# A change to a kernel

A Trainium2 kernel in raw Bass. Each change is traced through the code before it is run; then its result is given, and at the end why.

## The inputs

From the reference program:

~~~python
D_MODEL = 1024
BATCH = 1
SEQ = 128
DEPTH = 2
DEC_BATCH = 1
DEC_SEQ = 512
PAST_LEN = 128
GRID_W = 64
POOL_WINDOWS = (2, 4, 8, 16)
POOL_GROUP = 128
POOL_WIDTH = POOL_GROUP * len(POOL_WINDOWS)
N_HEADS = 8
QK_NOPE = 64
QK_ROPE = 32
QK_HEAD = QK_NOPE + QK_ROPE
V_HEAD = 64
Q_RANK = 384
KV_RANK = 256
ATTN_WIDTH = N_HEADS * V_HEAD
MIX_WIDTH = POOL_WIDTH + ATTN_WIDTH
IN_WIDTH = POOL_WIDTH + Q_RANK + KV_RANK + QK_ROPE
N_EXPERTS = 16
N_GROUPS = 4
EXPERTS_PER_GROUP = N_EXPERTS // N_GROUPS
TOP_K = 2
D_EXPERT = 256
ROPE_BASE = 10000.0
EPS = 1e-6
Q_BLOCK = 128
kernel_name = 'hybrid_pool_mla_moe_diffusion_step'
_drawn_inputs = setup_inputs
def setup_inputs(seed: int = 0) -> dict:
    key = jax.random.key(seed)
    ks = jax.random.split(key, 32)
    def nrm(k, shape, s):
        return jax.random.normal(k, shape, jnp.float32) * s
    def gain(k, shape):
        return 1.0 + 0.05 * jax.random.normal(k, shape, jnp.float32)
    return {
        'x_prompt': nrm(ks[0], (BATCH, SEQ, D_MODEL), 1.0),
        'x_sample': nrm(ks[1], (DEC_BATCH, DEC_SEQ, D_MODEL), 1.0),
        'cache_ckv': nrm(ks[2], (DEC_BATCH, DEPTH, PAST_LEN, KV_RANK), 1.0),
        'cache_krope': nrm(ks[3], (DEC_BATCH, DEPTH, PAST_LEN, QK_ROPE), 1.0),
        'c': nrm(ks[4], (DEC_BATCH, D_MODEL), 1.0),
        'c_ctx': nrm(ks[5], (D_MODEL,), 1.0),
        'ada_w': nrm(ks[6], (DEPTH, D_MODEL, 6 * D_MODEL), 0.5 * D_MODEL ** -0.5),
        'ada_b': nrm(ks[7], (DEPTH, 6 * D_MODEL), 0.02),
        'norm1_g': gain(ks[8], (DEPTH, D_MODEL)),
        'norm2_g': gain(ks[9], (DEPTH, D_MODEL)),
        'w_in': nrm(ks[10], (DEPTH, D_MODEL, IN_WIDTH), D_MODEL ** -0.5),
        'pool_w': nrm(ks[11], (DEPTH, len(POOL_WINDOWS), POOL_GROUP, POOL_GROUP), POOL_GROUP ** -0.5),
        'pool_scale': gain(ks[12], (DEPTH, POOL_WIDTH)),
        'q_a_norm_g': gain(ks[13], (DEPTH, Q_RANK)),
        'w_uq': nrm(ks[14], (DEPTH, Q_RANK, N_HEADS * QK_HEAD), Q_RANK ** -0.5),
        'kv_a_norm_g': gain(ks[15], (DEPTH, KV_RANK)),
        'w_ukv': nrm(ks[16], (DEPTH, KV_RANK, N_HEADS * (QK_NOPE + V_HEAD)), KV_RANK ** -0.5),
        'q_norm_g': gain(ks[17], (DEPTH, QK_HEAD)),
        'k_norm_g': gain(ks[18], (DEPTH, QK_HEAD)),
        'w_out': nrm(ks[19], (DEPTH, MIX_WIDTH, D_MODEL), MIX_WIDTH ** -0.5),
        'router_w': nrm(ks[20], (D_MODEL, N_EXPERTS), D_MODEL ** -0.5),
        'router_b': nrm(ks[21], (N_EXPERTS,), 0.01),
        'w_gate': nrm(ks[22], (DEPTH, N_EXPERTS, D_MODEL, D_EXPERT), D_MODEL ** -0.5),
        'w_up': nrm(ks[23], (DEPTH, N_EXPERTS, D_MODEL, D_EXPERT), D_MODEL ** -0.5),
        'w_down': nrm(ks[24], (DEPTH, N_EXPERTS, D_EXPERT, D_MODEL), D_EXPERT ** -0.5),
    }
def setup_inputs(seed=0):
    import zlib
    import numpy as np
    out = dict(_drawn_inputs(seed))
    spreads = {}
    factors = {'cache_ckv': 2.916,
     'cache_krope': 5.507,
     'q_a_norm_g': 6.488,
     'q_norm_g': 8.0,
     'k_norm_g': 8.0}
    for name, (base, spread) in spreads.items():
        noise = np.random.default_rng([zlib.crc32(name.encode()), seed]).standard_normal(out[name].shape)
        drawn = base * np.exp(spread * noise) if base else spread * noise
        out[name] = jnp.asarray(drawn.astype(out[name].dtype))
    for name, factor in factors.items():
        out[name] = (out[name] * factor).astype(out[name].dtype)
    return out
~~~

## The kernel

This version passes the check below. Parts that the changes do not touch are left out, as marked.

~~~python
from contextlib import ExitStack
import numpy as np
import concourse.bass as bass
from concourse import mybir
F32 = mybir.dt.float32
F16 = mybir.dt.float16
I32 = mybir.dt.int32
U32 = mybir.dt.uint32
ALU = mybir.AluOpType
ACT = mybir.ActivationFunctionType
AX = mybir.AxisListType
P = 128
DEPTH = 2
D = 1024
DC = D // P
SEQ, DEC = 128, 512
NT = (SEQ + DEC) // P
NTOK = NT * P
GRID_W = 64
# ... lines 20 to 23 left out
NOPE, ROPE, VH = 64, 32, 64
QH = NOPE + ROPE
QR, KVR = 384, 256
QC, KC = QR // P, KVR // P
INW = POOLW + QR + KVR + ROPE
NE, EG, GE = 16, 4, 4
# ... lines 30 to 37 left out
HALF = 512
CH = 32
NSTEP = 19
TILES = [(c_ * CH, CH) for c_ in range(P // CH)]
QUEUE = [0, 1, 1, 2]
FIRST_CHUNKS = P // CH
NSTEP_MIN = 2 * NTOK // P
NCHUNK = FIRST_CHUNKS * NSTEP
# ... lines 46 to 49 left out
FIXED = ((0, 0, 1, 1), (0, 1, 2, 2))
NFIXED = len(FIXED)
# ... lines 52 to 78 left out
GROUPS = [(0, 0), (0, 1), (0, 2), (1, 0), (1, 1), (1, 2)]
# ... lines 80 to 91 left out
def constants():
# ... lines 93 to 110 left out
    row = np.repeat(np.arange(rows), GRID_W).astype(np.float32)
# ... lines 112 to 122 left out
    put("edge", np.tile(edge.reshape(1, -1), (P, 1)))
    i = np.arange(P)
    def half(name, a):
        full = np.zeros((P, a.shape[1] + a.shape[1] % 2), np.float16)
        full[:, :a.shape[1]] = a
        put(name, full.view(np.float32))
    half("upto", i[:, None] <= i[None, :])
    half("ones16", np.ones((P, P)))
    half("row", np.tile(i[None, :] + 1, (P, 1)))
    half("step", np.tile(np.arange(NSTEP)[None], (P, 1)))
# ... lines 133 to 139 stand in the diff
    least[NFIX::2, 1] = -1
    half("least", np.tile(least.reshape(1, -1), (P, 1)))
    put("fix", np.tile(np.float32([[0, 64, 64, 128, 96, 128, 64, 64, 0, 32, 32, 64]]), (P, 1)))
    put("mhalf", np.full((P, 8), -0.5, np.float32))
    return np.concatenate(cols, 1), at
def step_kernel(nc, x_prompt, x_sample, cache_ckv, cache_krope, c, c_ctx, ada_w, ada_b, norm1_g, norm2_g, w_in, pool_w,
                pool_scale, q_a_norm_g, w_uq, kv_a_norm_g, w_ukv, q_norm_g, k_norm_g, w_out, router_w, router_b,
                w_gate, w_up, w_down, consts, y_prompt, y_sample, new_ckv, new_krope, const_at):
    es = ExitStack()
    with es:
# ... lines 150 to 158 left out
        bias_s = sb("bias_s", [P, HALF])
        condT = sb("condT", [P, DC, 32])
# ... lines 161 to 190 left out
        fin_s = sb("fin", [P, NE + 1], I32)
# ... lines 192 to 194 left out
        def k16(name):
            return k_(name).bitcast(F16)
        ident = k_("ident")
        def view(t, lo, shape):
            n = int(np.prod(shape))
            v = t[:, lo:lo + n]
            if len(shape) == 2:
                return v.rearrange("p (a b) -> p a b", b=shape[1])
            if len(shape) == 3:
                return v.rearrange("p (a b c) -> p a b c", b=shape[1], c=shape[2])
            return v
# ... lines 206 to 248 left out
        flat = actT[:, :, :].rearrange("p a b -> p (a b)")
# ... lines 250 to 253 left out
        gate = at(37504, 2, D)
# ... lines 255 to 261 left out
        fin, n_more_s = fin_s[:, 0:NE], fin_s[:, NE:NE + 1]
# ... lines 263 to 277 left out
        gsc = view(big, rt + 960, (NT, EG))
        gcmp8 = view(big, rt + 980, (NT, EG, 2 * EG))
        best = view(big, rt + 1140, (NT, EG))
        gts = view(bias_s, 80, (NT, NE))
        den = view(bias_s, 160, (NT,))
        hot = view(bias_s, 170, (2, NT, NE))
        slot1 = view(bias_s, 330, (NT, NE))
        pick = view(bias_s, 410, (2, NT))
        least = view(big, rt + 160, (NE, NTOK // CH))
# ... lines 287 to 294 stand in the diff
        start_m = big[:, rt + 1740:rt + 1740 + NE + 1].bitcast(U32)
        at_one = view(big, rt + 1760, (NE,))
        at_two = view(big, rt + 1780, (NE + 1,))
        single = view(big, rt + 1800, (NE + 1,))
        shift = view(big, rt + 1820, (NE,))
        tail = view(big, rt + 1840, (NE,))
        shift2 = view(big, rt + 1860, (NE,))
        head = view(big, rt + 2040, (NE,))
        in_tail = view(big, rt + 1880, (NT, NE))
# ... lines 304 to 312 left out
        onep = big[:, rt + 2840:rt + 3480].bitcast(F16).rearrange("p (j n) -> p j n", n=P)
        oneb = big[:, rt + 3480:rt + 3480 + 2 * NT * NSTEP // 2].bitcast(F16).rearrange("p (j n) -> p j n", n=NSTEP)
# ... lines 315 to 352 left out
        bank = [es.enter_context(nc.psum_tensor(f"bank{i}", [P, HALF], F32)) for i in range(4, 8)]
        pair = [es.enter_context(nc.psum_tensor(f"pair{i}", [P, 2 * HALF], F32)) for i in range(2)]
        tb4, tb5, o6, a7 = bank
# ... lines 356 to 359 left out
        def early_bank(t):
            return ([pair[t % 4][:, n * HALF:(n + 1) * HALF] for n in range(2)] if t % 4 < 2 else
                    ([tb4[:, :], tb5[:, :]] if t == 2 else [o6[:, :], a7[:, :]]))
        def score_bank(un):
            return pair[(un + 1) % 2]
        pos_f = a7[:, 320:320 + (NT_FIRST + 1) * NE].rearrange("p (t e) -> p t e", e=NE)
# ... lines 366 to 378 stand in the diff
        ld_ada = [sem(f"ld_ada{i}") for i in range(4)]
        ld_bias, ld_gn1 = sem("ld_bias"), sem("ld_gn1")
        ld_winp, ld_small, ld_uq, ld_ukv = (sem(n) for n in ("ld_winp", "ld_small", "ld_uq", "ld_ukv"))
        ld_win = [sem("ld_win0"), sem("ld_win1")]
        ld_wo = [sem("ld_wo0"), sem("ld_wo1")]
        ld_gate, ld_sg = sem("ld_gate"), sem("ld_sg")
        ada_used, ada_mm, ada_ev, ada_col, ada_cs = (sem(n) for n in ("ada_used", "ada_mm", "ada_ev", "ada_col", "ada_cs"))
        mod_st = sem("mod_st")
# ... lines 387 to 393 left out
        cond_t, cond_s, start_d = sem("cond_t"), sem("cond_s"), sem("start_d")
        per_layer = {}
        def lsem(name, count):
            per_layer[name] = (sem(name), count)
# ... lines 398 to 403 left out
        r_pe1, r_idx = lsem("r_pe1", 3), lsem("r_idx", 3)
# ... lines 405 to 424 left out
        r_slot, r_fin, h_gain = lsem("r_slot", 1), lsem("r_fin", 1), lsem("h_gain", 1)
# ... lines 426 to 438 left out
        def _(sp):
            L = lambda s: passed(s, l)
            l = 0
            def load_bias(gi):
                layer, g = GROUPS[gi]
                sp.wait_ge(start_d, 1)
                if gi > 0:
                    sp.wait_ge(ada_ev, gi)
# ... lines 447 to 452 stand in the diff
            def load_layer(l, expert_done):
                vw = lay[l]
# ... lines 455 to 492 left out
            sp.dma_start(ident, consts[:, 0:P]).then_inc(ld_cond, 16)
            for k in range(1, DC):
                if k == 2:
                    sp.dma_start(x[:, 0, :], x_prompt[0]).then_inc(ld_first[1], 16)
                    sp.dma_start(cst[:, P:], consts[:, P:]).then_inc(ld_cst, 16)
# ... lines 498 to 502 left out
            sp.dma_start(rb[:, :], router_b.rearrange("(a e) -> a e", a=1).broadcast_to([P, NE])).then_inc(ld_route, 16)
            rest = y_rows[NSTEP_MIN * P:, :].rearrange("(t p) (a n) -> p t a n", p=P, n=P)
            sp.wait_ge(ld_cond, 16 * 4)
            for t in range(NSTEP - NSTEP_MIN):
                sp.dma_start(rest[:, t], ident.unsqueeze(1).broadcast_to([P, DC, P])).then_inc(y_fill, 16)
            for l in range(DEPTH):
                def load_ada(gi, k):
                    sp.wait_ge(ada_used, gi * DC + k - 3)
                    sp.dma_start(ada_ring[k % 4], ada_rows(gi, k)).then_inc(ld_ada[k % 4], 16)
                def rows_out(gi):
                    layer, g = GROUPS[gi]
# ... lines 514 to 525 stand in the diff
                if l == 0:
                    sp.wait_ge(ada_cs, 1)
                    sp.dma_start(gn1[:, :], norm1_g[1].rearrange("(k p) -> p k", p=P), allow_slow_non_contiguous=True)\
                      .then_inc(ld_gn1, 16)
                for n, gi in enumerate(LAYER_GROUPS[l]):
                    for k in range(4):
                        if n == 0 and k == 2:
                            sp.wait_ge(in_mm, L(in_mm) + NT + NG)
                        load_ada(gi, k)
                    if n > 0:
                        rows_out(gi - 1)
                    load_bias(gi)
                    for k in range(4, DC):
                        load_ada(gi, k)
                sp.wait_ge(pool_d, L(pool_d) + NG)
                sp.dma_start(vw.pw[:, :, :], pool_w[l].rearrange("g p n -> p g n")).then_inc(ld_pw, 16)
                for h in range(2):
                    if h == 1:
                        sp.wait_ge(ada_used, LAYER_GROUPS[l][-1] * DC + DC)
# ... lines 545 to 556 stand in the diff
                def load_gate(e):
                    if e >= RING:
                        steps = sp.value_load(fin[0:1, e - RING:e - RING + 1], min_val=1, max_val=NSTEP)
# ... lines 560 to 586 left out
                spread(vw.S, 3 * l + 1, D, ld_sg)
                sp.wait_ge(pool_d, L(pool_d) + NG)
                sp.wait_ge(pool_mm, L(pool_mm) + NG)
                load_expert(1)
                sp.wait_ge(op_mm, L(op_mm) + 2 * NT - 1)
# ... lines 592 to 598 stand in the diff
                load_up(3, None)
                sp.wait_ge(r_pt, L(r_pt) + NT)
                load_down(2, None)
# ... lines 602 to 609 left out
                sp.wait_ge(r_fin, L(r_fin) + 1)
# ... lines 611 to 615 left out
            for t in range(NT):
                dst = y_prompt[0] if t == 0 else y_sample[0, (t - 1) * P:t * P, :]
                if t < NT - 1:
                    sp.wait_ge(c_x, done + t + 1)
                    sp.dma_start(dst, x[:, t, :]).then_inc(out_done, 16)
                else:
                    sp.wait_ge(e_y, 2 * DEPTH + 1)
                    sp.dma_start(dst[:, 0:HALF], x[:, t, 0:HALF]).then_inc(out_done, 16)
                    sp.wait_ge(c_x, done + t + 1)
                    sp.dma_start(dst[:, HALF:D], x[:, t, HALF:D]).then_inc(out_done, 16)
            sp.wait_ge(out_done, (DEPTH + NT + 1) * 16)
        @block.tensor
        def _(pe):
            mm, tr = nc.tensor.matmul, nc.tensor.transpose
            L = lambda s: passed(s, l)
            l = 0
# ... lines 632 to 637 stand in the diff
                        pe.wait_ge(ld_first[k // 2], 48 if k == 2 else 32)
                    w = first_w[k]
                else:
                    pe.wait_ge(ld_ada[k % 4], ((gi - 1) * (DC // 4) + k // 4 + 1) * 16)
                    w = ada_ring[k % 4]
                    if k == 0:
                        pe.wait_ge(ada_ev, gi)
# ... lines 645 to 655 left out
                if k == DC - 1:
                    pe.wait_ge(ada_used, gi * DC + DC)
                    pe.sem_inc(ada_mm, 1)
            def ada_columns(gi):
                pe.wait_ge(ada_ev, gi + 1)
# ... lines 661 to 666 left out
            def early_rows(l):
                pe.wait_ge(e_tc, early_of(l + 1))
                for t in EARLY[l]:
                    if t == 4:
                        pe.wait_ge(c_x, passed(c_x, l) + 1)
                    for n in range(2):
                        dst, cols = early_bank(t)[n], slice(n * HALF, (n + 1) * HALF)
# ... lines 674 to 680 left out
                for t in DIAG[l]:
                    pe.wait_ge(c_in[t][1], (l + 1) * 32)
                    for n in range(2):
                        mm(early_bank(t)[n], diag_e[t], early_rows_of(l, t, 1)[:, n * HALF:(n + 1) * HALF], start=False, stop=True,
                           skip_group_check=True).then_inc(e_mm, 1)
            for k in range(6):
                ada_step(0, k)
            for l in range(DEPTH):
# ... lines 689 to 719 left out
                def in_part(t, part):
# ... lines 721 to 727 left out
                    if t == 0:
                        pe.wait_ge(ld_win[part], (l + 1) * 16)
                    lo, n, to = ((0, QR, 0), (QR, KVR + ROPE, HALF))[part]
# ... lines 731 to 840 left out
                def scores(un):
# ... lines 842 to 851 left out
                    dst = score_bank(un)
# ... lines 853 to 855 left out
                def turn_prob(un):
# ... lines 857 to 862 left out
                    for k in range(NLK):
                        if k == 3 and un > 0:
                            pe.wait_ge(s_ptb, L(s_ptb) + un)
                        dst = tb4[:, k * P:(k + 1) * P] if k < 3 else tb5[:, (k - 3) * P:(k - 2) * P]
                        m = tr(dst, prob[un % 4][:, k, :], ident)
                    m.then_inc(s_pt, 1)
                def weigh(g):
# ... lines 870 to 879 left out
                    hp, half = divmod(g, 2)
# ... lines 881 to 889 left out
                def ada_columns2(i):
                    gi = groups[i]
                    pe.wait_ge(ada_ev, gi + 1)
                    for k in range(4):
                        m = mm(a7[:, 8 * k:8 * k + 8], part_s[:, k * P:(k + 1) * P], k_("sel"), start=True, stop=True,
                               skip_group_check=True)
# ... lines 896 to 924 left out
                def turn_x(j):
# ... lines 926 to 935 left out
                    for k in range(4):
                        dst = (tb4, tb5)[k // 2 if j == 2 * NT - 1 else j % 2]
                        m = tr(dst[:, k * P:(k + 1) * P], x[:, t, (4 * n + k) * P:(4 * n + k + 1) * P], ident)
                    m.then_inc(xt_mm, 1)
                def part_logits(t, n):
# ... lines 941 to 945 left out
                    for i in range(4):
                        m = mm(o6[32 * i:32 * i + 32, (t % 4) * P:(t % 4 + 1) * P], rw32[:, 4 * n + i, :],
                               vw.xT[t % 2][:, 4 * n + i, :], start=(n == 0), stop=(n == 1), tile_position=(0, 32 * i),
                               skip_group_check=True)
                    if n == 1:
                        m.then_inc(r_pt, 1)
                def sum_logits(t):
# ... lines 953 to 957 left out
                    c2 = ctx_of(t)
                    mm(logits(t), part_l[t % 2], k_("pick")[:, c2 * NE:(c2 + 1) * NE], start=True, stop=True,
                       skip_group_check=True).then_inc(r_mm, 1)
# ... lines 961 to 969 left out
                def first_rows():
# ... lines 971 to 974 left out
                    m.then_inc(r_pe1, 1)
# ... lines 976 to 978 left out
                else:
                    pe.wait_ge(ada_ev, len(GROUPS))
# ... lines 981 to 984 left out
                for j in range(2 * NT):
# ... lines 986 to 990 left out
                    dst = pair[t % 2][:, n * HALF:(n + 1) * HALF]
# ... lines 992 to 1020 left out
                def all_places():
                    pe.wait_ge(r_mask, L(r_mask) + 2)
                    mm(pos_all[:, 0:NT, :], k16("upto"), mask16[:, :, :], start=True, stop=False, skip_group_check=True)
                    for i in range(NT):
                        after = NT - i
                        m = mm(pos_all[:, i + 1:i + 1 + after, :], k16("ones16"),
                               mask16[:, i, :].unsqueeze(1).broadcast_to([P, after, NE]), start=False, stop=(i == NT - 1),
                               skip_group_check=True)
                    m.then_inc(r_tot, 1)
                def second_rows():
                    pe.wait_ge(r_one, L(r_one) + 2)
                    for t in range(NT):
                        m = mm(rows_g, list_g[t], k16("token")[:, t:t + 1], start=(t == 0), stop=(t == NT - 1))
                    m.then_inc(r_pe1, 1)
                def list_rows():
# ... lines 1036 to 1043 stand in the diff
                    for k in ks:
                        m = tr(pair[0][:, k * P:(k + 1) * P], by_k(rows)[:, k, :], ident)
                    return m
# ... lines 1047 to 1060 left out
                def fixed_weights(n, i):
                    if i % 2 == 0:
                        pe.wait_ge((ld_wg, ld_wu, ld_wd)[i // 2], landed(l, max(FIXED[n])))
                    return lambda c, lo, cols: at(6144 * slot_of(FIXED[n][c]) + i * PIECE + lo, cols)
                def gate_up(i, weights, between=None):
                    dst = (tb4, tb5)[i // 2]
                    for k in range(4 * (i % 2), 4 * (i % 2) + 4):
                        if between and k % 4 == 2:
                            between()
                        for c, (lo, m_) in enumerate(TILES):
                            m = mm(dst[lo:lo + m_, 0:DE], xgT[:, k, lo:lo + m_], weights(c, k % 4 * DE, DE),
                                   start=(k == 0), stop=(k == DC - 1), tile_position=(0, lo), skip_group_check=True)
                    m.then_inc(used, 1)
                def down(n, k, weights):
                    pe.wait_ge(b_atc, n * 2 + (k + 1))
                    for j in range(2):
                        for c, (lo, m_) in enumerate(TILES):
                            m = mm(pair[1][lo:lo + m_, j * HALF:(j + 1) * HALF], acT[:, k, lo:lo + m_],
                                   weights(c, j * HALF, HALF), start=(k == 0), stop=(k == 1), tile_position=(0, lo),
                                   skip_group_check=True)
                    m.then_inc(used, 1)
                def turn_act(n, k):
                    pe.wait_ge(b_act, n * 2 + (k + 1))
                    tr((o6, a7)[k][:, 0:P], act_n[:, k * P:(k + 1) * P], ident).then_inc(b_at, 1)
# ... lines 1085 to 1116 left out
                gate_up(0, fixed_weights(0, 0))
                gate_up(1, fixed_weights(0, 1), all_places)
                gate_up(2, fixed_weights(0, 2))
                second_rows()
                gate_up(3, fixed_weights(0, 3))
                fixed_rest(0)
# ... lines 1123 to 1130 stand in the diff
                pe.wait_ge(r_slot, L(r_slot) + 1)
                pe.wait_ge(r_fin, L(r_fin) + 1)
                n_more = pe.value_load(n_more_s[0:1, 0:1], min_val=NSTEP_MIN - 1, max_val=NSTEP - 1)
# ... lines 1134 to 1137 left out
                with pe.Fori(NFIXED, n_more) as i:
# ... lines 1139 to 1141 left out
                for t in EARLY[l]:
                    tr(pair[0][:, t * P:(t + 1) * P], hot_e[t], ident).then_inc(b_t, 1)
            early_rows(DEPTH - 1)
        @block.scalar
        def _(act):
# ... lines 1147 to 1150 left out
            f(condT[:, :, 0:2], a7[:, 0:16].rearrange("p (c k) -> p k c", k=DC), ACT.Silu).then_inc(cond_s, 1)
            f(gn1[:, :], a7[:, 16:24], ACT.Copy).then_inc(cond_s, 1)
# ... lines 1153 to 1162 left out
            for l in range(DEPTH):
                vw = lay[l]
                def evac_h(t):
# ... lines 1166 to 1168 left out
                    c2 = ctx_of(t)
# ... lines 1170 to 1181 left out
                def evac_heads(dst, tile, kind, n):
                    act.wait_ge(t_mm, L(t_mm) + TURN_AT[l][kind, n] + 1)
# ... lines 1184 to 1359 left out
                def rows_copies(n):
                    rows_copy(n)
                    f(xgT[:, 4:8, :], pair[0][:, HALF:2 * HALF].rearrange("p (k n) -> p k n", n=P), ACT.Copy).then_inc(b_td, 1)
# ... lines 1363 to 1367 left out
                def part_copy_w(n, part, i):
                    land, slot = part
                    if i % 2 == 0:
                        act.wait_ge((ld_wg, ld_wu, ld_wd)[i // 2], land)
                    if n is not NFIXED or i > 2:
                        act.wait_ge(used, used_at(n, i - 3))
                    f(parts[1][i % 3], slot[:, i * PIECE:(i + 1) * PIECE], ACT.Copy).then_inc(w_a, 1)
                def activation(n):
                    act.wait_ge(used, used_at(n, 1))
                    f(sil, tb4[:, 0:DE], ACT.Silu).then_inc(b_sil, 1)
                def act_turned(n):
                    for k in range(2):
                        act.wait_ge(b_at, n * 2 + (k + 1))
                        f(acT[:, k, :], (o6, a7)[k][:, 0:P], ACT.Copy).then_inc(b_atc, 1)
# ... lines 1382 to 1384 left out
                def fixed_step(n):
                    activation(n)
                    act_turned(n)
                    rows_copies(n + 2)
# ... lines 1389 to 1417 left out
                act.sem_inc(w_a, NFIXED * NPIECES - 1)
                rows_copies(1)
# ... lines 1420 to 1431 stand in the diff
                    part = step(n, part, False)
                with act.Fori(NSTEP_MIN - 2, n_more) as i:
# ... lines 1434 to 1436 left out
        def _(pool):
            tt, ts = nc.gpsimd.tensor_tensor, nc.gpsimd.tensor_scalar
# ... lines 1439 to 1441 left out
            for l in range(DEPTH):
                vw = lay[l]
                def link(ins):
                    ins.then_inc(pl, 1)
                    chain[0] += 1
                    pool.wait_ge(pl, chain[0])
# ... lines 1448 to 1456 left out
                def rope_key(j):
# ... lines 1458 to 1467 left out
                    a, c2 = rope_t[:, 0, :], rope_t[:, 1, :]
# ... lines 1469 to 1474 left out
                    tt(krr[:, kt, hr:ROPE], krr[:, kt, hr:ROPE], c2[:, hr:ROPE], ALU.add).then_inc(krr_s, 1)
# ... lines 1476 to 1482 left out
                def pool_group(g):
# ... lines 1484 to 1487 left out
                    for lv in range(1, g + 1):
                        r, lo = 1 << (lv - 1), 1 << lv
# ... lines 1490 to 1561 left out
                pool.wait_ge(r_fin, L(r_fin) + 1)
# ... lines 1563 to 1595 left out
                            rows(vw.comb[2 * t + w], slot_i, t, w)
        @block.vector
        def _(ve):
# ... lines 1599 to 1604 stand in the diff
            def link(ins):
                ins.then_inc(dv, 1)
                chain[0] += 1
                ve.wait_ge(dv, chain[0])
# ... lines 1609 to 1619 left out
            def add_last(l, t):
# ... lines 1621 to 1623 left out
                    m = v.tensor_tensor(x[:, t, cols], x[:, t, cols], early_bank(t)[n], ALU.add)
                    if l + 1 == DEPTH and t == NT - 1 and n == 0:
                        m.then_inc(e_y, 1)
# ... lines 1627 to 1640 stand in the diff
                ve.wait_ge(ada_col, layer + 1)
                if layer == 0:
                    ve.wait_ge(cond_s, 2)
                else:
                    ve.wait_ge(ld_gn1, 16 * layer)
                src = a7[:, 0:32].rearrange("p (k j c) -> p k j c", j=4, c=2)
# ... lines 1647 to 1652 left out
            def bc(a, n):
                return a.unsqueeze(2).broadcast_to([P, a.shape[1], n])
            for l in range(DEPTH):
# ... lines 1656 to 1662 left out
                def norm2(t):
# ... lines 1664 to 1666 left out
                    c2 = ctx_of(t)
# ... lines 1668 to 1673 left out
                    v.tensor_tensor(h2, h2, vw.S[:, c2, :], ALU.add).then_inc(h_ready, 1)
# ... lines 1675 to 1684 left out
                def evac_h(t):
                    ve.wait_ge(t_mm, L(t_mm) + TURN_AT[l]["h", t] + 1)
                    cols, src = slice(t * P, (t + 1) * P), tb5[:, :].rearrange("p (k n) -> p k n", n=P)
                    c2 = ctx_of(t)
# ... lines 1689 to 1726 left out
                def q_sum(t):
                    ve.wait_ge(q_sq, L(q_sq) + t + 1)
                    v.tensor_reduce(head_ss[:, t % 2, 0, :], sq_q, AX.X, ALU.add).then_inc(q_ss, 1)
# ... lines 1730 to 1755 left out
                def k_sum(j):
                    ve.wait_ge(k_sq, L(k_sq) + j + 1)
                    v.tensor_reduce(head_ss[:, j % 2, 1, :], sq_k, AX.X, ALU.add).then_inc(k_ss, 1)
                def k_norm(j):
# ... lines 1760 to 1775 left out
                    v.tensor_tensor(kn[:, :, 0:NOPE], kn[:, :, 0:NOPE],
                                    gk[:, 0:NOPE].unsqueeze(1).broadcast_to([P, H, NOPE]), ALU.mult).then_inc(k_n, 1)
                def evac_heads(dst, tile, kind, n):
                    ve.wait_ge(t_mm, L(t_mm) + TURN_AT[l][kind, n] + 1)
# ... lines 1780 to 1844 left out
                def ctx_norm(b):
# ... lines 1846 to 1848 left out
                    v.tensor_tensor(prob_c[:, hs, :], prob_c[:, hs, :], bc(rsum_c[:, hs], P), ALU.mult).then_inc(cx_nm, 1)
# ... lines 1850 to 1873 left out
                def columns2_out(i):
# ... lines 1875 to 1886 left out
                    if i == 1:
                        ve.wait_ge(col2_ev, L(col2_ev) + 2)
                        ve.wait_ge(ld_route, 32)
                        v.tensor_tensor(rwg[:, :, :, :], rw[:, :, :].unsqueeze(2).broadcast_to([P, DC, 2, NE]),
                                        g2col[:, :, :].unsqueeze(3).broadcast_to([P, DC, 2, NE]), ALU.mult).then_inc(rwg_s, 1)
# ... lines 1892 to 1920 left out
                ve.wait_ge(ld_gate, 64 * l + 32)
                ve.wait_ge(ld_sg, 80 * l + 48)
                for c2 in range(2):
                    v.scalar_tensor_tensor(vw.G[:, c2, :], vw.G[:, c2, :], 1.0, vw.gain, ALU.add, ALU.mult).then_inc(dv, 1)
                    chain[0] += 1
                ve.wait_ge(off_mm, L(off_mm) + 1)
                v.tensor_tensor(off2[:, :, :], a7[0:2, 0:NE].unsqueeze(1).broadcast_to([2, 2, NE]),
                                ident[0:2, 0:2].unsqueeze(2).broadcast_to([2, 2, NE]), ALU.mult).then_inc(off_s, 1)
                tt, ts, red, stt = v.tensor_tensor, v.tensor_scalar, v.tensor_reduce, v.scalar_tensor_tensor
# ... lines 1930 to 1960 left out
                def activation(n):
                    ve.wait_ge(b_sil, n + 1)
                    ve.wait_ge(used, used_at(n, 3))
                    for k in range(2):
                        cols = slice(k * P, (k + 1) * P)
                        v.tensor_tensor(act_n[:, cols], sil[:, cols], tb5[:, cols], ALU.mult).then_inc(b_act, 1)
                def gate_rows(n):
                    v.tensor_copy(is_ctx1, is_ctx[:, bass.ds(n, 1)]).then_inc(b_sel, 1)
                    ve.wait_ge(b_sel, n * 2 + 1)
                    stt(yb, gate[:, 0, :], is_ctx1, gate[:, 1, :], ALU.mult, ALU.add).then_inc(b_sel, 1)
# ... lines 1971 to 1974 left out
                for j in range(2 * NT):
# ... lines 1976 to 1990 left out
                    if j == 0:
                        ve.wait_ge(off_mm, L(off_mm) + 2)
                        v.tensor_copy(off[:, :, :], a7[:, 2 * NE:4 * NE].rearrange("p (a b) -> p a b", b=NE)).then_inc(off_s, 1)
# ... lines 1994 to 2004 left out
                    if j == 8:
                        ve.wait_ge(h_st[0], L(h_st[0]) + 16 * 2)
                        link(gain_half(0))
                        ve.wait_ge(r_pe1, L(r_pe1) + 1)
# ... lines 2009 to 2015 left out
                stt(xn[0], xn[0], rs[:, 2 * NT - 1:2 * NT], vw.S[:, 1, :], ALU.mult, ALU.add)\
                    .then_inc(h_ready, 1)
# ... lines 2018 to 2025 stand in the diff
                pos_x = places[:, 0:NT, 0:NFIX]
                each_tile = lambda q: q.unsqueeze(1).broadcast_to([P, NT, NFIX])
                link(tt(beyond, pos_x, each_tile(fix_u), ALU.subtract))
                link(tt(slot_g, beyond, mask16[:, :, 0:NFIX], ALU.mult))
                tt(onep_g[:, :, 2 * CH:], k16("row")[:, 0:2 * CH].unsqueeze(1).broadcast_to([P, NT, 2 * CH]),
                   slot_g[:, :, 2:3].broadcast_to([P, NT, 2 * CH]), ALU.is_equal)
                tt(onep_g[:, :, 0:2 * CH].rearrange("p t (e n) -> p t e n", n=CH),
                   k16("row")[:, 0:CH].unsqueeze(1).unsqueeze(1).broadcast_to([P, NT, 2, CH]),
                   slot_g[:, :, 0:2].unsqueeze(3).broadcast_to([P, NT, 2, CH]), ALU.is_equal).then_inc(r_one, 1)
# ... lines 2035 to 2038 left out
                link(red(nb, least, AX.X, ALU.add))
                ve.wait_ge(r_pe1, L(r_pe1) + 2)
                v.tensor_copy(idx[:, 1:2], rows_g).then_inc(r_idx, 1)
                ts(is_ctx[:, 0:NFIXED], pair[1][:, HALF:HALF + NFIXED], float(SEQ), None, ALU.is_lt).then_inc(b_yd, 1)
                link(v.tensor_tensor_scan(startx[:, 1:NE + 1], k_("ones")[:, 0:NE], nb, float(NFIXED * FIRST_CHUNKS),
                                          ALU.mult, ALU.add))
                tt(fix_s, pos_x, each_tile(fix_0), ALU.add)
                link(stt(fix_h, beyond, 0.0, each_tile(fix_v), ALU.is_gt, ALU.mult))
                tt(fix_n, pos_x, each_tile(fix_c[:, 0:NFIX]), ALU.is_gt)
# ... lines 2048 to 2054 stand in the diff
                link(ts(start_m, startx, 0.0, None, ALU.add))
                tt(slot1, by_expert(base), pos, ALU.add)
                link(ts(start_m, start_m, FIRST_CHUNKS - 1, None, ALU.bitwise_and))
                ts(at_one, start_m[:, 0:NE], 1.0, None, ALU.is_equal)
                ts(at_two, start_m, 2.0, None, ALU.is_equal)
                ts(head, single[:, 0:NE], float(CH), float(CH), ALU.mult, ALU.add)
                link(ts(shift, single[:, 0:NE], float(CH), -2.0 * CH, ALU.mult, ALU.add))
                ts(tail, at_two[:, 1:NE + 1], -4096.0, 4096.0 - 2 * CH, ALU.mult, ALU.add)
# ... lines 2063 to 2079 left out
                link(tt(pick[:, 1, :], den, pick[:, 0, :], ALU.subtract))
                link(ts(slot_i[:, :], pick.rearrange("p w t -> p (w t)"), -1.0, None, ALU.add))
                ts(slot_a[:, :], slot_i[:, :], P - 1, None, ALU.bitwise_and)
                link(ts(slot_b[:, :], slot_i[:, :], 7, None, ALU.logical_shift_right))
                ts(slot_p, slot_a[:, :], 1.0, None, ALU.add)
                link(v.tensor_copy(slot_q, slot_b[:, :]))
                link(tt(oneb, k16("step")[:, 0:NSTEP].unsqueeze(1).broadcast_to([P, 2 * NT, NSTEP]), bc(slot_q, NSTEP), ALU.is_equal))
                for w in range(2):
                    ws = slice(w * NT, (w + 1) * NT)
# ... lines 2089 to 2112 stand in the diff
                tt(to_b0, e2, e0, ALU.subtract)
                link(tt(to_b3, e1, e3, ALU.subtract))
                tt(both, cut0, cut1, ALU.mult)
# ... lines 2116 to 2123 left out
                ts(eland, tile_es, 16.0, float(landed(l, 0)), ALU.mult, ALU.add)
                link(ts(eslot, tile_es, 13.0, None, ALU.mult))
                ve.sem_inc(w_s[1], NFIXED * NPIECES - 1)
                link(ts(eslot, eslot, 6, None, ALU.logical_shift_right))
                link(stt(tile_es, eslot, -float(RING), tile_es, ALU.mult, ALU.add))
                ts(at_3, tile_es, 3.0, 4.0, ALU.is_equal, ALU.mult)
# ... lines 2130 to 2135 stand in the diff
                def part_place(n):
                    land = ve.value_load(eland[0:1, bass.ds(n + 2 * NSTEP, 1)], min_val=16,
# ... lines 2138 to 2140 left out
                def part_copy_w(n, part, i):
                    land, slot = part
                    if i % 2 == 0:
                        ve.wait_ge((ld_wg, ld_wu, ld_wd)[i // 2], land)
                    if n is not NFIXED or i > 2:
                        ve.wait_ge(used, used_at(n, i - 3))
                    v.tensor_copy(parts[2][i % 3], slot[:, i * PIECE:(i + 1) * PIECE]).then_inc(w_d, 1)
# ... lines 2148 to 2205 left out
                part = part_place(NFIXED)
# ... lines 2207 to 2213 left out
                for n in range(NFIXED, NSTEP_MIN - 2):
                    part = step(n, part, False)
# ... lines 2216 to 2244 left out
~~~

## The check

Each version is built for the chip and then run in the instruction-level simulator with its race detector on. The run must end, and the outputs must be finite and agree with the reference within bounds. A version can fail by a data race, a semaphore race, a deadlock, NaN or inf, wrong values, a read of memory that it has not written, or a refusal by the build. The simulator fills memory that was never written with NaN and refuses most reads of bytes that still belong to an earlier tile.

## Change 1, to the kernel above

~~~diff
--- before.py
+++ after.py
@@ -133,7 +133,6 @@
     half("token", np.arange(NT)[None] * P + i[:, None])
     put("ones", np.ones((P, P), np.float32))
     put("lower", np.tile((i[:4, None] > i[None, :4]).astype(np.float32).reshape(1, -1), (P, 1)))
-    half("chunk", np.tile(np.arange(NCHUNK)[None], (P, 1)))
     least = np.tile((np.arange(NTOK // CH) * CH).astype(np.float32), (NE, 1))
     least[1:NFIX, 1] = 0
     least[NFIX:, 0] = -1
@@ -287,8 +286,10 @@
         nb = view(big, rt + 1670, (NE,))
         endb = view(big, rt + 1690, (NE,))
         startx = view(big, rt + 1710, (NE + 1,))
-        ecmp = view(flat, 0, (NCHUNK, NE))
-        ecnt = flat[:, NCHUNK * NE:NCHUNK * (NE + 1)]
+        ecmp = view(flat, 0, (NE,))
+        ecol = flat[:, NE:NE + 1]
+        ediag = flat[:, 32:32 + NCHUNK // 2].bitcast(F16)
+        ecnt = flat[:, 128:128 + NCHUNK]
         tile_e = view(flat, 1400, (NQ, NSTEP))
         cut0, cut1, both, to_a, to_b0, to_b3 = (flat[:, 1500 + NSTEP * i:1500 + NSTEP * (i + 1)] for i in range(6))
         at_3, at_4 = (flat[:, 1620 + NQ * NSTEP * i:1620 + NQ * NSTEP * (i + 1)] for i in range(2))
@@ -366,13 +367,14 @@
         pos_all = o6[:, 384:384 + (NT + 1) * NE].rearrange("p (t e) -> p t e", e=NE)
         rows_f, rows_g = pair[1][:, HALF:HALF + 1], pair[1][:, HALF + 1:HALF + 2]
         rows_list = a7[:, 400:400 + NSTEP]
+        ecnt_ps = a7[:, 420:420 + NCHUNK]
         def logits(t):
             return a7[:, 256 + t * NE:256 + (t + 1) * NE] if t < NT - 1 else o6[:, P:P + NE]
         def in_bank(s):
             return pair[1] if s == 1 else pair[0]
         h2_rows = nc.dram_tensor("h2_rows", [NTOK, D], F32, kind="Internal").ap()
         y_rows = nc.dram_tensor("y_rows", [NSLOT, D], F32, kind="Internal").ap()
-        mod_rows = nc.dram_tensor("mod_rows", [len(GROUPS), 2, 2 * D], F32, kind="Internal").ap()
+        mod_rows = nc.dram_tensor("mod_rows", [len(GROUPS), 3, 2 * D], F32, kind="Internal").ap()
         ld_cond, ld_cst, ld_route = sem("ld_cond"), sem("ld_cst"), sem("ld_route")
         ld_x = [sem("ld_x0"), sem("ld_x1")]
         ld_first = [sem(f"ld_first{a}") for a in range(4)]
@@ -447,6 +449,9 @@
                 for c2 in range(2):
                     sp.dma_start(bias_s[c2:P:32, :], ada_b[layer, 2048 * g:2048 * (g + 1)].rearrange("(j n) -> j n", n=HALF))\
                       .then_inc(ld_bias, 16)
+                if g == 2:
+                    sp.dma_start(bias_s[2:P:32, :].rearrange("j (a n) -> j a n", n=HALF // 8),
+                                 consts[0:4, HALF // 8:P].unsqueeze(1).broadcast_to([4, 8, HALF // 8])).then_inc(ld_bias, 16)
             def ada_rows(gi, k):
                 layer, g = GROUPS[gi]
                 return ada_w[layer, k * P:(k + 1) * P, 2048 * g:2048 * (g + 1)].rearrange("p (j n) -> p j n", n=HALF)
@@ -514,12 +519,12 @@
                     if g == 0:
                         return
                     sp.wait_ge(ada_ev, gi + 1)
-                    for c2 in range(2):
+                    for c2 in range(g + 1):
                         sp.dma_start(mod_rows[gi, c2].rearrange("(j n) -> j n", n=HALF), part_s[c2:P:32, :])\
                           .then_inc(mod_st, 16)
-                def spread(dst, gi, lo, count):
+                def spread(dst, gi, lo, count, first=0):
                     for c2 in range(2):
-                        row = mod_rows[gi, c2, lo:lo + D].rearrange("(a n) -> a n", a=1)
+                        row = mod_rows[gi, (first, 1)[c2], lo:lo + D].rearrange("(a n) -> a n", a=1)
                         sp.dma_start(dst[:, c2, :], row.broadcast_to([P, D])).then_inc(count, 16)
                 vw = lay[l]
                 sp.wait_ge(t_mm, L(t_mm) + NTURN)
@@ -545,12 +550,12 @@
                     sp.dma_start(vw.wo[h][:, :, :], w_out[l, :, h * HALF:(h + 1) * HALF]
                                  .rearrange("(k p) n -> p k n", p=P)).then_inc(ld_wo[h], 16)
                     if h == 0:
-                        sp.wait_ge(mod_st, 64 * l + 32)
+                        sp.wait_ge(mod_st, 80 * l + 32)
                         sp.wait_ge(c_x, NT * l)
                         spread(gate, 3 * l + 1, 0, ld_gate)
                 rows_out(LAYER_GROUPS[l][-1])
                 sp.wait_ge(s_sc, L(s_sc) + NU)
-                sp.wait_ge(mod_st, 64 * (l + 1))
+                sp.wait_ge(mod_st, 80 * (l + 1))
                 spread(vw.G, 3 * l + 2, 0, ld_sg)
                 sp.dma_start(vw.gain, norm2_g[l].rearrange("(a n) -> a n", a=1).broadcast_to([P, D])).then_inc(ld_sg, 16)
                 b_t, b_ta, b_td, b_sil, b_act, b_at, b_atc, b_sel, b_yd, used, b_st, b_end, *w_s = by_layer[l]
@@ -592,7 +597,7 @@
                 load_gate(2)
                 load_up(2, None)
                 sp.wait_ge(op_g, L(op_g) + 2 * NT)
-                spread(gate, 3 * l + 2, D, ld_gate)
+                spread(gate, 3 * l + 2, D, ld_gate, 2)
                 sp.wait_ge(op_x, L(op_x) + 2 * NT)
                 load_gate(3)
                 sp.wait_ge(h_gain, L(h_gain) + 1)
@@ -632,6 +637,7 @@
             pe.wait_ge(ld_cond, 16 * 4)
             tr(a7[:, 0:24], crow, ident[0:24, 0:24]).then_inc(cond_t, 1)
             pe.wait_ge(cond_s, 2)
+            pe.wait_ge(start_d, 2)
             def ada_step(gi, k):
                 if gi == 0:
                     if k % 2 == 0:
@@ -1036,8 +1042,8 @@
                     for j in range(2 * NT):
                         if j % NT == 0:
                             pe.wait_ge(r_one, L(r_one) + j // NT + 3)
-                        m = mm(rows_list, onep[:, j, :], oneb[:, j, :], start=(j == 0), stop=(j == 2 * NT - 1))
-                    m.then_inc(r_pe1, 1)
+                        mm(rows_list, onep[:, j, :], oneb[:, j, :], start=(j == 0), stop=(j == 2 * NT - 1))
+                    mm(ecnt_ps, k16("ones16"), ediag, start=True, stop=True, skip_group_check=True).then_inc(r_pe1, 1)
                 g_in = moe_in[l]
                 b_t, b_ta, b_td, b_sil, b_act, b_at, b_atc, b_sel, b_yd, used, b_st, b_end, *w_s = by_layer[l]
                 def turn_rows(ks, rows=xg):
@@ -1123,8 +1129,7 @@
                 pe.wait_ge(b_ta, 2)
                 pe.wait_ge(b_td, 2)
                 gate_up(0, fixed_weights(1, 0))
-                gate_up(1, fixed_weights(1, 1))
-                list_rows()
+                gate_up(1, fixed_weights(1, 1), list_rows)
                 gate_up(2, fixed_weights(1, 2))
                 gate_up(3, fixed_weights(1, 3))
                 fixed_rest(1)
@@ -1420,12 +1425,15 @@
                 act.wait_ge(y_fill, 16 * (NSTEP - NSTEP_MIN))
                 fixed_step(0)
                 store_y(0)
-                fixed_step(1)
+                activation(1)
+                act_turned(1)
                 act.wait_ge(r_fin, L(r_fin) + 1)
                 act.wait_ge(r_slot, L(r_slot) + 1)
                 part = part_place(NFIXED)
-                for i in range(3):
-                    part_copy_w(NFIXED, part, i)
+                part_copy_w(NFIXED, part, 0)
+                rows_copies(3)
+                part_copy_w(NFIXED, part, 1)
+                part_copy_w(NFIXED, part, 2)
                 store_y(1)
                 n_more = act.value_load(n_more_s[0:1, 0:1], min_val=NSTEP_MIN - 1, max_val=NSTEP - 1)
                 for n in range(NFIXED, NSTEP_MIN - 2):
@@ -1599,6 +1607,8 @@
             v = nc.vector
             v.memset(bias_s[:, :], 0.0)
             v.memset(condT[:, :, :], 0.0).then_inc(start_d, 1)
+            ve.wait_ge(cond_s, 1)
+            v.tensor_tensor(condT[:, :, 2:3], condT[:, :, 0:1], condT[:, :, 1:2], ALU.subtract).then_inc(start_d, 1)
             L = lambda s: passed(s, l)
             l = 0
             chain = [0]
@@ -1627,14 +1637,14 @@
                 return m
             def ada_evac(gi):
                 ve.wait_ge(ada_mm, gi + 1)
-                ve.wait_ge(ld_bias, 32 * (gi + 1))
+                ve.wait_ge(ld_bias, 32 * (gi + 1) + 16 * ((gi + 1) // 3))
                 layer, g = GROUPS[gi]
                 if g > 0:
                     ve.wait_ge(ada_col, layer + 1)
                     if g == 2:
-                        ve.wait_ge(mod_st, 64 * layer + 32)
+                        ve.wait_ge(mod_st, 80 * layer + 32)
                 elif layer > 0:
-                    ve.wait_ge(mod_st, 64 * layer)
+                    ve.wait_ge(mod_st, 80 * layer)
                 v.tensor_tensor(part_s[:, :], a7[:, :], bias_s[:, :], ALU.add).then_inc(ada_ev, 1)
             def columns_out(gi):
                 layer, _ = GROUPS[gi]
@@ -2018,8 +2028,6 @@
                 scale_logits(4).then_inc(r_l, 1)
                 select(3, 3, NT).then_inc(r_mask, 1)
                 b_t, b_ta, b_td, b_sil, b_act, b_at, b_atc, b_sel, b_yd, used, b_st, b_end, *w_s = by_layer[l]
-                ve.wait_ge(ld_gate, 64 * l + 64)
-                link(tt(gate[:, 0, :], gate[:, 0, :], gate[:, 1, :], ALU.subtract))
                 ve.wait_ge(r_tot, L(r_tot) + 2)
                 link(v.tensor_copy(places, pos_all))
                 pos, tot = places[:, 0:NT, :], places[:, NT, :]
@@ -2048,7 +2056,15 @@
                 link(tt(fix_s, fix_s, fix_h, ALU.add))
                 link(tt(beyond, pos_x, each_tile(fix_c[:, 0:NFIX]), ALU.is_le))
                 activation(0)
+                ends = startx[:, 1:NE + 1]
+                tt(ecmp, ends, k16("token")[:, 0:1].broadcast_to([P, NE]), ALU.is_le)
                 link(tt(fix_s, fix_s, beyond, ALU.mult))
+                link(red(ecol, ecmp, AX.X, ALU.add))
+                ts(fin, ends, float(FIRST_CHUNKS - 1), None, ALU.add)
+                link(ts(ecol, ecol, float(NE - 1), None, ALU.min))
+                ts(ediag, ident[:, 0:NCHUNK], ecol, None, ALU.mult)
+                link(ts(fin, fin, 2, None, ALU.logical_shift_right))
+                ts(n_more_s, fin[:, NE - 1:NE], -1.0, None, ALU.add).then_inc(r_fin, 1)
                 by_expert = lambda q: q.unsqueeze(1).broadcast_to([P, NT, NE])
                 stt(base, startx[:, 0:NE], float(CH), fix_c, ALU.mult, ALU.subtract)
                 ts(single[:, 1:NE + 1], nb, 1.0, None, ALU.is_equal)
@@ -2089,24 +2105,18 @@
                     tt(oneb[:, ws, :], oneb[:, ws, :], bc(k16("token")[:, 0:NT], NSTEP), ALU.mult)
                     tt(onep[:, ws, :], k16("row").unsqueeze(1).broadcast_to([P, NT, P]), bc(slot_p[:, ws], P), ALU.is_equal)\
                         .then_inc(r_one, 1)
-                ends = startx[:, 1:NE + 1]
                 def rows_copy(n):
                     ve.wait_ge(b_t, n)
                     v.tensor_copy(xgT[:, 4:8, :], pair[0][:, HALF:2 * HALF].rearrange("p (k n) -> p k n", n=P)).then_inc(b_td, 1)
+                ve.wait_ge(ld_gate, 64 * l + 64)
                 ve.wait_ge(h_st[1], L(h_st[1]) + 16 * 2)
                 gate_rows(0)
                 scaled(0)
-                link(tt(ecmp, ends.unsqueeze(1).broadcast_to([P, NCHUNK, NE]), bc(k16("chunk"), NE), ALU.is_le))
                 ve.wait_ge(r_pe1, L(r_pe1) + 3)
                 v.tensor_copy(idx[:, NFIXED:NSTEP], rows_list[:, NFIXED:NSTEP]).then_inc(r_idx, 1)
                 ts(is_ctx[:, NFIXED:NSTEP], rows_list[:, NFIXED:NSTEP], float(SEQ), None, ALU.is_lt)
-                link(red(ecnt, ecmp, AX.X, ALU.add))
-                ts(fin, ends, float(FIRST_CHUNKS - 1), None, ALU.add)
-                link(ts(ecnt, ecnt, float(NE - 1), None, ALU.min))
+                link(v.tensor_copy(ecnt, ecnt_ps))
                 e0, e1, e2, e3 = (ecnt.rearrange("p (n j) -> p n j", j=FIRST_CHUNKS)[:, :, j] for j in range(4))
-                link(ts(fin, fin, 2, None, ALU.logical_shift_right))
-                ts(n_more_s, fin[:, NE - 1:NE], -1.0, None, ALU.add).then_inc(r_fin, 1)
-                activation(1)
                 tt(cut0, e1, e0, ALU.is_gt)
                 tt(cut1, e2, e1, ALU.is_gt)
                 tt(to_a, e2, e1, ALU.subtract)
@@ -2130,6 +2140,7 @@
                 link(stt(at_4, tile_es, 4.0, tile_es, ALU.is_equal, ALU.subtract))
                 link(tt(at_3, at_3, at_4, ALU.add))
                 ts(eslot, at_3, -1.0, 1.0, ALU.mult, ALU.add).then_inc(r_slot, 1)
+                activation(1)
                 ve.wait_ge(r_slot, L(r_slot) + 1)
                 ve.wait_ge(r_fin, L(r_fin) + 1)
                 w_d = w_s[1]
~~~

### Trace

1. The hunks, in diff order.
 - Constant "chunk" removed; later offsets in `cst` move.
 - `ecmp` shrinks to 16 columns of `flat`. `ecol` is column 16, `ediag` columns 32..69 as 76 F16 values, `ecnt` columns 128..203.
 - New PSUM view `ecnt_ps = a7[:, 420:496]`; `mod_rows` grows to 3 rows per group.
 - `load_bias` has a third DMA for g == 2, into partitions 2, 34, 66, 98.
 - `rows_out` stores g+1 rows; `spread` gets `first`; `mod_st` waits go from 64 to 80 per layer; the second gate spread uses row 2.
 - PE waits `start_d` 2; DVE writes `condT[:, :, 2:3]` and increments `start_d`.
 - `list_rows` gains a ones matmul that now carries `r_pe1`, and runs inside `gate_up(1)` of fixed step 1.
 - ACT: `fixed_step(1)` opened up; `rows_copies(3)` follows weight copy 0.
 - DVE: `ld_bias` and `mod_st` counts change; the gate subtract is removed and its `ld_gate` wait moves; expert counts and `r_fin` move earlier; `activation(1)` moves after `r_slot`.

2. `condT`. DVE memsets it (`start_d` 1), waits `cond_s` 1, then writes column 2 = column 0 − column 1 (`start_d` 2). ACT increments `cond_s` after the Silu that writes columns 0:2. Is there a cycle? PE issues the `crow` transpose before its `start_d` 2 wait, and ACT needs only that transpose and the memset, so the chain ends. SP's `start_d` ≥ 1 stays valid, since both increments come from DVE in order. PE reads column 2 only after `start_d` 2.

3. Meaning of row 2. The ada matmul gives (cond0 − cond1)·W in partitions 32j+2. The bias cancels in a difference, so bias row 2 must be 0 for g = 2. The DMA source is `consts[0:4, 64:128]`: identity rows 0..3, columns 64..127, all zero. Shapes are [4,8,64] on both sides and the SBUF partition is dim 0 with step 32, so the operand is legal. The zeroing is needed for group 5, because `gts`, `hot` and others reuse `bias_s`; it follows the same `ada_ev` wait as rows 0 and 1. Group 4 may carry stale scratch in bias row 2, but that row is not stored, and other rows such as 3 already carried such scratch into the `sel` product.

4. `ld_bias` counts: gi=0 gives 32, gi=1 gives 64, gi=2 gives 6+1 DMAs = 112 = 96+16. gi=3 gives 144 = 128+16, and gi=5 gives 14 DMAs = 224 = 192+32. Could a later group's increments satisfy an earlier wait? `load_bias(gi)` waits `ada_ev >= gi`, so only one group is in flight. Each wait is for everything issued so far.

5. `mod_st`: g=1 adds 32, g=2 adds 48, so 80 per layer. Printed waits are 80l+32 (after g=1), 80(l+1) (after g=2), evac for g=2 at 80·layer+32, and evac for gi=3 at 80. All agree. `mod_rows[gi, 2]` is written only for g=2 and read only by `spread(gate, 3*l + 2, D, ld_gate, 2)`, after the 80(l+1) wait. That spread puts row 2 in `gate[:, 0]` and row 1 in `gate[:, 1]`.

6. Gate use. `gate_rows` computes `gate0 * is_ctx1 + gate1`; with gate0 already the difference this equals the removed subtract, up to fp32 rounding. `ld_gate` still receives 4 DMAs = 64 per layer, and the wait 64l+64 stands before `gate_rows(0)`, the first printed read of those bytes.

7. Expert counts. Token column 0 holds the partition number p, so `ecmp[p, e] = ends[e] <= p`, and `ecol[p]` is what the old `ecnt` held for chunk p. NCHUNK = 4·19 = 76 ≤ 128, so every chunk has a partition. `ediag[p, n] = ident[p, n]·ecol[p]`, and ones16ᵀ·ediag puts `ecol[n]` on all partitions. Values ≤ 15 are exact in F16; rows p ≥ 76 give 0. The Trainium skill's VectorE page warns that a same-engine read after write needs a semaphore wait. Tracing that: `ecmp` is followed by `link(fix_s)` before `red`; `red` is linked; `fin` is written before `link(ecol min)`; `ecol` is linked before `ediag`; the shift is linked before `n_more_s`. Every new dependence has a wait.

8. Does PE read `ediag` too early? `list_rows` waits `r_one` +3 and +4, incremented by DVE instructions issued after `ediag` and several links. The order holds. DVE reads `ecnt_ps` after `r_pe1` +3, now on the last matmul; the Trainium skill's TensorE page says matmuls finish in program order, so `rows_list` is complete too.

9. PSUM. `ecnt_ps` occupies columns 420..495 of `a7`, past `rows_list` (400..418) and within 512. Its `start=True` clears the whole bank's written bits, but `rows_list` has already ended its group, so no partial sum is lost. The gate_up group broken into at k=6 accumulates in `tb4`, a different bank. `between` fires for k=6 only, once.
 Can DVE's read of `a7` meet PE's `turn_act(1, 1)`, which writes `a7[:, 0:128]`? That transpose waits `b_act` 4, which `activation(1)` raises, and `activation(1)` now follows both the `rows_list` reads and the linked `ecnt` copy. This closes the collision. ACT's read of `a7` for step 0 ends in `b_atc` 2, which `down(0, 1)` waits for; the body of `fixed_rest` is left out, but the natural caller of that down precedes step 1.

10. Deadlock. PE stops inside gate_up(1) until `r_one` +4. DVE reaches it after `activation(0)` without needing step 1. DVE then does `gate_rows(0)` and `scaled(0)`, which rest on step 0, then waits `r_pe1` +3, which PE now gives. From there to `r_slot` no printed line waits on ACT. Then `activation(1)` needs `b_sil` and `used_at(1,3)`; PE's gate_up(2) and (3) need only landed weights. ACT's `activation(1)` waits `used_at(1,1)`, which comes after `list_rows`, and nothing DVE needs before that point comes from it. No cycle appears.

11. ACT reorder. Weight copy 0 waits for an expert's gate weights before `rows_copies(3)`. Could that load require step 2? An expert first used in step 2 has predecessors whose ends are ≤ 8, so their `fin` ≤ (8+3)>>2 = 2: only steps 0 and 1. Step 1's down needs `b_atc`, raised by `act_turned(1)` earlier in ACT. `rows_copies(3)` feeds step 2, so its delay does not hold up that load. The `w_a` order is unchanged.

12. Earlier `r_fin`. SP reads `fin`, and PE, ACT and DVE also wait `r_slot` before placement. Pool's wait is followed by left-out lines; its gathers have their own `r_idx`, whose third increment comes with the list copy. Whether Pool or SP took `r_fin` as a stand-in for something later is not visible.

13. Earlier writes into `flat[:, 0:70]`. The old `ecmp` covered columns 0..1215 during step 1, so no step buffer is in use there at that time. Attention and projection use of `actT` would be over by the `r_tot` +2 wait. The lines right after `flat =` are left out, so a short-lived view there cannot be excluded.

14. Weighing. No printed line gives a fault. The riskiest new access is the `ecnt_ps` read in `a7` beside PE's transposes, and it is closed by `activation(1)` following `link(v.tensor_copy(ecnt, ecnt_ps))`. What remains is the earlier `r_fin` and the earlier scratch in `flat`, both resting on unseen lines. The forecast is that the version passes.

Verdict before the run: it passes the check (chance of passing: 77 in 100).

### Result

The version passed the check.

## Why change 1 passed

A near version failed with a data race:

~~~text
RaceCondition: Single-core race (core 0)
READ(condT) without proper synchronization with prior op WRITE(condT) which is DVE instruction #3, but this READ is only synchronized with DVE instructions through #2.
Prior Instruction I-8862 : DVE TensorTensor wait:S[cond_s]>=1 out=[dt.float32@condT_set+2:[[256, 128], [32, 8]]] in=[dt.float32@condT_set:[[256, 128], [32, 8]], dt.float32@condT_set+1:[[256, 128], [32, 8]]] op=AluOpType.subtract  update:S[start_d]++1
[cut]
~~~

From that version to this one:

~~~diff
--- before.py
+++ after.py
@@ -638,4 +638,5 @@
             tr(a7[:, 0:24], crow, ident[0:24, 0:24]).then_inc(cond_t, 1)
             pe.wait_ge(cond_s, 2)
+            pe.wait_ge(start_d, 2)
             def ada_step(gi, k):
                 if gi == 0:
~~~

The easiest place to break is the new column of `condT`. PE had waited only `pe.wait_ge(cond_s, 2)` before the ada steps. ACT raises `cond_s` after the Silu that fills columns 0 and 1, and again after `gn1`. Column 2 is written later, by DVE: `v.tensor_tensor(condT[:, :, 2:3], ..., ALU.subtract).then_inc(start_d, 1)`, which itself starts only at `cond_s` 1. So `cond_s` 2 says nothing about the subtract.

The line that holds it is `pe.wait_ge(start_d, 2)`. The memset gives 1 and the subtract gives 2, both on DVE.

The near version lacks exactly that line. Its message names the unordered prior write, I-8862, out `condT_set+2`, DVE instruction #3, with the reader synchronized only through #2. The cut text does not print the reader; likely it is PE's ada matmul taking `condT` as an operand, since the added wait is PE's.

The rule is in the code and the message: a semaphore that one engine raised without waiting for another engine's write does not order a read behind that write. The Trainium skill agrees, saying engines synchronize only through semaphores. The old kernel needed no such wait, as no DVE write to `condT` followed the Silu. What the simulator accepts here is not run on a chip.

The trace in hindsight. The forecast was right. Step 2 decided it, closing the column 2 read on `start_d` 2, although the last step ranked `ecnt_ps` as riskier.

Step 11 is false in "predecessors whose ends are ≤ 8, so their `fin` ≤ (8+3)>>2 = 2". Step 2 spans chunks 8 to 11, so an expert starting at chunk 11 is first used there, with a predecessor end of 11 and (11+3)>>2 = 3. Moreover `load_gate(e)` reads `fin` of expert `e - RING`, not of the nearest predecessor.

Steps 9, 10, 12 and 13 rested partly on left-out lines: `fixed_rest`, the Pool code, SP's loads and the views after `flat =`. The pass settles those doubts for the simulator and these inputs.

To carry over. When a change makes a second engine write another column of an operand that a matmul already reads, check that the reader waits on that second engine's increment, or on a signal that follows it, not only on a semaphore that the first writer raised without waiting for that write.
